# A change to a kernel

A Trainium2 kernel in Tile. Each change is traced through the code before it is run; then its result is given, and at the end why.

## The inputs

From the reference program:

~~~python
D_MODEL = 2048
BATCH = 1
SEQ = 256
DEPTH = 1
CHUNK = 64
PLE_DIM = 256
DN_HEADS = 16
DN_HEAD_DIM = 128
DN_WIDTH = DN_HEADS * DN_HEAD_DIM
SHORT_CONV = 4
CONV_CH = D_MODEL
CONV_KERNEL = 31
N_BRANCHES = 2
EPS = 1e-6
IN_SIZES = (3 * DN_WIDTH,
            DN_WIDTH,
            DN_HEADS,
            DN_HEADS,
            2 * CONV_CH,
            CONV_CH,
            N_BRANCHES * D_MODEL)
IN_COLS = sum(IN_SIZES)
DEPTH_2 = 2
N_MEM = 256
N_A_LAYERS = DEPTH_2 // 2
N_B_LAYERS = DEPTH_2 - N_A_LAYERS
HEAD_DIM = 128
MIX_WIDTH = D_MODEL
MEM_HEADS = 4
MEM_WIDTH = MEM_HEADS * HEAD_DIM
BRANCH_WIDTH = MIX_WIDTH - MEM_WIDTH
POOL_WINDOWS = (2, 4, 8, 16)
N_POOL_GROUPS = len(POOL_WINDOWS)
POOL_GROUP = BRANCH_WIDTH // N_POOL_GROUPS
MOBA_HEADS = BRANCH_WIDTH // HEAD_DIM
MOBA_BLOCK = 256
MOBA_TOPK = 3
Q_CHUNK = 64
IN_WIDTH = 2 * BRANCH_WIDTH + 2 * MEM_WIDTH
DEEPNORM_ALPHA = (2 * DEPTH_2) ** 0.25
DEEPNORM_BETA = (8 * DEPTH_2) ** -0.25
LN_EPS = 1e-5
def setup_inputs(seed=0):
    out = dict(first_inputs(seed))
    for name, value in second_inputs(seed + 1).items():
        if name != "x":
            out[name + "_2"] = value
    return out
def setup_inputs(seed=0):
    import zlib
    import numpy as np
    out = dict(_drawn_inputs(seed))
    spreads = {}
    factors = {'b_gate': 8.0,
     'b_dw': 3.751,
     'ln_g': 2.9,
     'ln_b': 8.0,
     'pool_scale_2': 23.804,
     'g_dn_out': 2.844,
     'mem_2': 3.883,
     'w_mem_kv_2': 3.765}
    for name, (base, spread) in spreads.items():
        noise = np.random.default_rng([zlib.crc32(name.encode()), seed]).standard_normal(out[name].shape)
        drawn = base * np.exp(spread * noise) if base else spread * noise
        out[name] = __import__('jax').numpy.asarray(drawn.astype(out[name].dtype))
    for name, factor in factors.items():
        out[name] = (out[name] * factor).astype(out[name].dtype)
    return out
~~~

## The kernel

This version passes the check below. Parts that the changes do not touch are left out, as marked.

~~~python
import math
from contextlib import ExitStack
import concourse.bass as bass
import concourse.tile as tile
from concourse import mybir
from concourse.masks import make_identity
from concourse._compat import with_exitstack
F32 = mybir.dt.float32
F32R = mybir.dt.float32r
AF = mybir.ActivationFunctionType
OP = mybir.AluOpType
PSUM = bass.MemoryType.PSUM
DRAM = bass.MemoryType.DRAM
D = 2048
T = 256
KT = D // 128
NP = KT // 2
HEADS = 16
ALPHA = 4.0 ** 0.25
HSCALE = 128.0 ** -0.5
NTILES = 58
def R(ap):
    return ap.bitcast(F32R)
class Split:
    def __init__(self):
        self.h = [None] * NP
        self.l = [None] * NP
    def hi(self, kt):
        return R(self.h[kt // 2])[:, kt % 2, :]
    def lo(self, kt):
        return R(self.l[kt // 2])[:, kt % 2, :]
class Meter:
    def __init__(self, eng, cost):
        self.eng, self.cost, self.used = eng, cost, 0.0
    def __getattr__(self, name):
        f = getattr(self.eng, name)
        def g(*a, **k):
            o = k.get("out", a[0] if a else None)
            n = 1
            for d in o.shape[1:]:
                n *= d
            self.used += self.cost(name, n, a)
            return f(*a, **k)
        return g
def dve_cost(name, n, a):
    return 0.07 + 1.04e-3 * n
def pe_cost(name, n, a):
    if name == "transpose":
        return 0.107
    return max(n / 2400 + 0.0025, 0.06) if a[1].dtype == F32R else max(n / 600, 0.2)
class Unit:
    def __init__(self, src, a, b, need=(), native=False):
        self.src, self.a, self.b = src, a, b
        self.parts = [[], [], [], []]
        self.need = need
        self.native = native
        self.hook = None
@with_exitstack
def kernel_body(ctx: ExitStack, tc: tile.TileContext, I, out, dbg=None):
    nc = tc.nc
    PE, ACT, DVE = Meter(nc.tensor, pe_cost), nc.scalar, Meter(nc.vector, dve_cost)
    POOL, SP = nc.gpsimd, nc.sync
    cp = ctx.enter_context(tc.tile_pool(name="cp", bufs=1))
    sl = ctx.enter_context(tc.tile_pool(name="sl", bufs=3))
    wk = ctx.enter_context(tc.tile_pool(name="wk", bufs=NTILES))
    sm = ctx.enter_context(tc.tile_pool(name="sm", bufs=4))
    pm = ctx.enter_context(tc.tile_pool(name="pm", bufs=2, space=PSUM))
    px = ctx.enter_context(tc.tile_pool(name="px", bufs=6, space=PSUM))
    dr = ctx.enter_context(tc.tile_pool(name="dr", bufs=2, space=DRAM))
    ctx.enter_context(tc.manual_schedule())
    count = [0]
    def w(n="w"):
        count[0] += 1
        return wk.tile([128, 2, 256], F32, name=f"{n}_{count[0]}", tag="w")
    def small(cols):
        count[0] += 1
        return sm.tile([128, 32], F32, name=f"s_{count[0]}", tag="small", bufs=10)[:, 0:cols]
    def pside(shape):
        import sys as _s
        name = _s._getframe(1).f_code.co_name + str(_s._getframe(1).f_lineno)
        count[0] += 1
        n = 1
        for s in shape[1:]:
            n *= s
        t = px.tile([128, 512], F32, name=f"{name}_{count[0]}", tag="px")[:, 0:n]
        if len(shape) == 3:
            return t.rearrange("p (a b) -> p a b", a=shape[1])
        if len(shape) == 4:
            return t.rearrange("p (a b c) -> p a b c", a=shape[1], b=shape[2])
        return t
    ident = cp.tile([128, 128], F32)
    make_identity(nc, ident)
    ones = cp.tile([128, 1], F32)
    POOL.memset(ones, 1.0)
    triu = cp.tile([128, 128], F32)
    POOL.memset(triu, 1.0)
    POOL.affine_select(out=triu, in_=triu, pattern=[[1, 128]], compare_op=OP.is_ge, fill=0.0,
                       base=0, channel_multiplier=-1)
    strict = cp.tile([128, 128], F32)
    POOL.memset(strict, 1.0)
    POOL.affine_select(out=strict, in_=strict, pattern=[[-1, 128]], compare_op=OP.is_gt, fill=0.0,
                       base=0, channel_multiplier=1)
    pwr = cp.tile([128, 8], F32)
    POOL.memset(pwr[:, 0:4], -0.5)
    POOL.memset(pwr[:, 4:8], 0.5)
    def col(t, c):
        return t[:, c:c + 1]
    side, back = [], []
    ready = set()
    def start(g):
        side.append([g, 0])
    def step(lst, s):
        if s[1] > 0:
            s[1] -= 1
            return
        try:
            k = next(s[0])
            s[1] = (k or 1) - 1
        except StopIteration:
            lst.remove(s)
    def pump():
        DVE.used = max(DVE.used - 0.75 * PE.used, -1.5)
        PE.used = 0.0
        for s in list(side):
            step(side, s)
        for s in list(back):
            step(back, s)
    def wait_for(key):
        while key not in ready:
            yield
    def require(keys):
        for k in keys:
            n = 0
            while k not in ready:
                pump()
                n += 1
                assert n < 5000, k
    units = []
    LOADS, SPLITS = 5, 2
    def load(u):
        count[0] += 1
        u.raw = sl.tile([128, u.a, u.b], F32, name=f"raw_{count[0]}", tag="raw", bufs=4)
        if u is units[0]:
            SP.dma_start(u.raw[:, 0:4], u.src[:, 0:4])
            SP.dma_start(u.raw[:, 4:8], u.src[:, 4:8])
        else:
            SP.dma_start(u.raw, u.src)
    def split_part(u, half, which="hl"):
        if u.native:
            return
        if half == 0 and "h" in which:
            count[0] += 1
            u.wh = sl.tile([128, u.a, u.b], F32R, name=f"wh_{count[0]}", tag="wh", bufs=3)
            u.wl = sl.tile([128, u.a, u.b], F32R, name=f"wl_{count[0]}", tag="wl", bufs=3)
        n = u.a * u.b // 2
        raw, hi, lo = (x.rearrange("p a b -> p (a b)")[:, half * n:half * n + n]
                       for x in (u.raw, u.wh, u.wl))
        if "h" in which:
            ACT.activation(hi, raw, AF.Copy)
        if "l" in which:
            DVE.tensor_tensor(out=lo, in0=raw, in1=hi.bitcast(F32), op=OP.subtract)
            if half == 1:
                u.raw = None
    def run_units(first):
# ... lines 165 to 176 left out
        for n in range(n_all):
# ... lines 178 to 181 left out
            for q in range(4):
                if (n, q) in ((0, 3), (1, 1), (1, 3)):
                    load(units[4 + n * (q + 1) // 2])
                if n > 1 and q == 0 and n + LOADS < n_all:
                    load(units[n + LOADS])
                if n > 1 and n + SPLITS < n_all:
                    split_part(units[n + SPLITS], q // 2, "hl"[q % 2])
                for m, half, which in early.pop(4 * n + q, ()):
# ... lines 190 to 195 left out
    def spread(u, fs):
        n = -(-len(fs) // 4)
        for i, f in enumerate(fs):
            u.parts[i // n].append(f)
    def group(wt, c0, act, evac, key=(), row_major=False, each=None, hook=None, apart=False):
        box = {}
        for half in range(2):
# ... lines 203 to 209 left out
            for k in range(8):
                for i in range(2):
                    def f(u, k=k, i=i, half=half):
                        kt = half * 8 + k
                        first = kt == 0 and (i == 0 or apart)
                        last = kt == KT - 1 and (i == 1 or apart)
                        if first and apart:
                            box[i] = pside([128, 2, 256])
                        elif first:
                            count[0] += 1
                            t = pm.tile([128, 2, 256], F32, name=f"pm_{count[0]}", tag="pm")
                            box[0] = box[1] = t
                        ps = box[i][:, i, :]
                        if row_major:
                            xh = act.hi(kt)[:, i * 128:(i + 1) * 128]
                            xl = act.lo(kt)[:, i * 128:(i + 1) * 128]
                            PE.matmul(ps, xh, u.wh[:, k, :], start=first, stop=False,
                                      skip_group_check=True)
                            PE.matmul(ps, xh, u.wl[:, k, :], start=False, stop=False,
                                      skip_group_check=True)
                            PE.matmul(ps, xl, u.wh[:, k, :], start=False, stop=last,
                                      skip_group_check=True)
                        else:
                            s = slice(i * 128, (i + 1) * 128)
                            PE.matmul(ps, u.wh[:, k, s], act.hi(kt), start=first, stop=False,
                                      skip_group_check=True)
                            PE.matmul(ps, u.wh[:, k, s], act.lo(kt), start=False, stop=False,
                                      skip_group_check=True)
                            PE.matmul(ps, u.wl[:, k, s], act.hi(kt), start=False, stop=last,
                                      skip_group_check=True)
                        if last:
                            side.insert(0, [evac(box[i], i) if apart else evac(box[i]), 0])
                    fs.append(f)
            if apart and half:
                fs = fs[0::2] + fs[1::2]
            spread(u, fs)
            units.append(u)
    def split_act(dst, p, src):
        dst.h[p] = w("h")
        dst.l[p] = w("l")
        ACT.activation(R(dst.h[p]), src, AF.Copy)
        DVE.tensor_tensor(out=R(dst.l[p]), in0=src, in1=dst.h[p], op=OP.subtract)
    def split_late(dst, p, src, key):
        dst.h[p] = w("h")
        ACT.activation(R(dst.h[p]), src, AF.Copy)
        yield
        dst.l[p] = w("l")
        DVE.tensor_tensor(out=R(dst.l[p]), in0=src, in1=dst.h[p], op=OP.subtract)
        ready.add(key)
    def bcast_rows(cols, n):
        ps = pside([128, n, 128])
        for i in range(n):
            PE.transpose(ps[:, i, :], cols[:, i:i + 1].to_broadcast([128, 128]), ident)
        return ps
    def add_up(acc, src):
        if acc is not None:
            DVE.tensor_tensor(out=src, in0=acc, in1=src, op=OP.add)
        return src
    def channel_sums(acc):
        ps = pside([128, 2])
        for m in range(2):
            for i in range(2):
                PE.matmul(ps[:, m:m + 1], acc[:, i, m * 128:(m + 1) * 128], ones,
                          start=(i == 0), stop=(i == 1))
        return ps
    def rstd(dst, src, scale, eps):
        n = dst.shape[1]
        DVE.tensor_scalar(dst, src, scale, eps, op0=OP.mult, op1=OP.add)
        POOL.tensor_tensor(out=dst, in0=dst, in1=pwr[:, 0:n], op=OP.pow)
    def kview(ap):
        return ap.rearrange("(k p) c -> p k c", p=128)
    W_IN = kview(I["w_in"][0])
    W_A = kview(I["w_br_a"][0])
    W_B = kview(I["w_br_b"][0])
    W_O = kview(I["w_out"][0])
    W_PG = kview(I["w_ple_gate"][0])
    W_PP = kview(I["w_ple_proj"][0])
# ... lines 287 to 289 left out
    W_KVS = kview(I["w_kv_shared_2"])
    C_ZA, C_BA, C_GA, C_GB, C_ZB, C_G = 6144, 8192, 8224, 10272, 12320, 14368
    V1 = cp.tile([128, 128], F32)
    V2 = cp.tile([128, 77], F32)
    WC = cp.tile([128, 192], F32)
    WD = cp.tile([128, 496], F32)
    G_PRE, B_DW, LN_G, LN_B, G_POST, G_PLE, B_GATE = 0, 16, 32, 48, 64, 80, 96
    LN_G2, LN_B2, POOL_S, G_DN = 0, 32, 64, 76
    def rows(ap):
        return ap.rearrange("(c p) -> c p", p=128)
    def load_vectors1():
        t = w("v1")[:, 0, 0:128]
        r0 = 0
        for ap in (I["b_dw"][0], I["ln_g"][0], I["ln_b"][0], I["g_post"][0],
                   I["g_ple"][0], I["b_gate"][0]):
            n = ap.shape[0] // 128
            SP.dma_start(t[r0:r0 + n, :], rows(ap))
            r0 += n
        return t
    def put_vectors1(t):
        ps = pside([128, 128])
        PE.transpose(ps[:, 16:128], t[0:112], ident[0:112, 0:112])
        DVE.tensor_copy(V1[:, 16:64], ps[:, 16:64])
        DVE.tensor_scalar(V1[:, 64:128], ps[:, 64:128], 0.5, None, op0=OP.mult)
# ... lines 314 to 333 left out
        ps = pside([128, 512])
# ... lines 335 to 342 left out
        ps = pside([128, 512])
# ... lines 344 to 349 left out
    H = Split()
    def norm_in():
        xs, pss = [], {}
        def transposes(p):
            pss[p] = pside([128, 2, 256])
            for i in range(2):
                for m in range(2):
                    PE.transpose(pss[p][:, i, m * 128:(m + 1) * 128],
                                 xs[p][:, m, i * 128:(i + 1) * 128], ident)
        for p in range(NP):
            xs.append(w("x"))
            SP.dma_start(xs[p], token_pairs(I["x"][0], p))
            if p == 0:
                g = w("g")[0:16, 0, 0:128]
                ACT.dma_start(g, rows(I["g_pre"][0]))
        load(units[0])
        load(units[1])
        t1 = load_vectors1()
        ssq = small(16).rearrange("p (m k) -> p m k", m=2)
        for p in range(NP):
            junk = w("jk")
            ACT.activation(junk[:, 0], xs[p][:, 0], AF.Square, accum_out=ssq[:, 0, p:p + 1])
            DVE.scalar_tensor_tensor(junk[:, 1], xs[p][:, 1], 1.0, xs[p][:, 1], op0=OP.mult,
                                     op1=OP.mult, accum_out=ssq[:, 1, p:p + 1])
            if p == 0:
                ps = pside([128, 16])
                PE.transpose(ps, g, ident[0:16, 0:16])
                DVE.tensor_copy(V1[:, 0:16], ps)
            if p < 4:
                transposes(p)
        r = small(2)
        DVE.tensor_reduce(out=r, in_=ssq, op=OP.add, axis=mybir.AxisListType.X)
        rstd(r, r, 1.0 / D, 1e-6)
        ps = bcast_rows(r, 2)
        rb = w("rb")[:, 0]
        ACT.activation(rb, ps.rearrange("p a b -> p (a b)"), AF.Copy)
        for n in range(NP + 1):
            if n in (0, 1, 3, 5):
                split_part(units[n // 3], (n + 1) // 2 % 2, "h")
            if n > 0:
                p = n - 1
                H.l[p] = w("l")
                DVE.tensor_tensor(out=R(H.l[p]), in0=xs[p], in1=H.h[p], op=OP.subtract)
            if n < NP:
                for i in range(2):
                    DVE.scalar_tensor_tensor(xs[n][:, i], pss[n][:, i], col(V1, G_PRE + 2 * n + i),
                                             rb, op0=OP.mult, op1=OP.mult)
                del pss[n]
                H.h[n] = w("h")
                ACT.activation(R(H.h[n]), xs[n], AF.Copy)
                if n + 4 < NP:
                    transposes(n + 4)
            if n in (0, 2, 4, 6):
                split_part(units[n // 4], n // 2 % 2, "l")
            if n > 0:
                yield
        put_vectors1(t1)
        ready.add("h7")
    gs = cp.tile([128, 2, HEADS], F32)
    bet = cp.tile([128, 2, HEADS], F32)
    ekend = cp.tile([128, HEADS], F32)
    egc1 = cp.tile([128, HEADS], F32)
    def decays():
        raw = w("wba").rearrange("p a b -> p (a b)").rearrange("p (k c) -> p k c", c=32)
        SP.dma_start(raw, W_IN[:, :, C_BA:C_BA + 32])
        cst = w("abc").rearrange("p a b -> p (a b)")
        SP.dma_start(cst[:, 0:16], I["a_log"][0:1, :].to_broadcast([128, 16]))
        SP.dma_start(cst[:, 16:32], I["dt_bias"][0:1, :].to_broadcast([128, 16]))
        yield from wait_for("h7")
        wh = w("wbah").rearrange("p a b -> p (a b)").rearrange("p (k c) -> p k c", c=32)
        wl = w("wbal").rearrange("p a b -> p (a b)").rearrange("p (k c) -> p k c", c=32)
        ACT.activation(R(wh), raw, AF.Copy)
        DVE.tensor_tensor(out=R(wl), in0=raw, in1=wh, op=OP.subtract)
        yield 2
        ps = pside([128, 256])
        for kt in range(KT):
            PE.matmul(ps[0:32], R(wh)[:, kt], H.hi(kt), start=(kt == 0), stop=False)
            PE.matmul(ps[0:32], R(wh)[:, kt], H.lo(kt), start=False, stop=False)
            PE.matmul(ps[0:32], R(wl)[:, kt], H.hi(kt), start=False, stop=(kt == KT - 1))
            if kt % 4 == 3:
                yield
        ba = w("ba")[0:32, 0]
        ACT.activation(ba, ps[0:32], AF.Copy)
        yield
        ps = pside([128, 2, 32])
        for m in range(2):
            PE.transpose(ps[:, m], ba[:, m * 128:(m + 1) * 128], ident[0:32, 0:32])
        yield
        q = [cst[:, 64 + 32 * i:96 + 32 * i].rearrange("p (c h) -> p c h", c=2) for i in range(6)]
        ACT.activation(bet, ps[:, :, 0:16], AF.Tanh, scale=0.5)
        DVE.tensor_tensor(out=q[0], in0=ps[:, :, 16:32],
                          in1=cst[:, None, 16:32].to_broadcast([128, 2, 16]), op=OP.add)
        DVE.tensor_scalar(bet, bet, 0.5, 0.5, op0=OP.mult, op1=OP.add)
        DVE.scalar_tensor_tensor(q[1], q[0], -1.0, q[0], op0=OP.mult, op1=OP.max)
        ACT.activation(cst[:, 32:48], cst[:, 0:16], AF.Exp)
        ACT.activation(q[1], q[1], AF.Exp, scale=-1.0)
        yield
        DVE.tensor_scalar(q[2], q[1], 2.0, None, op0=OP.add)
        DVE.reciprocal(q[2], q[2])
        DVE.tensor_tensor(out=q[2], in0=q[1], in1=q[2], op=OP.mult)
        DVE.tensor_tensor(out=q[3], in0=q[2], in1=q[2], op=OP.mult)
        DVE.tensor_scalar(q[4], q[3], 1.0 / 17.0, None, op0=OP.mult)
        for d in (15, 13, 11, 9, 7, 5, 3):
            DVE.scalar_tensor_tensor(q[4], q[4], 1.0 / d, q[3], op0=OP.add, op1=OP.mult)
        DVE.scalar_tensor_tensor(q[4], q[4], 1.0, q[2], op0=OP.add, op1=OP.mult)
        DVE.tensor_scalar(q[0], q[0], 0.0, None, op0=OP.max)
        DVE.scalar_tensor_tensor(q[4], q[4], 2.0, q[0], op0=OP.mult, op1=OP.add)
        DVE.scalar_tensor_tensor(gs, q[4], -1.0,
                                 cst[:, None, 32:48].to_broadcast([128, 2, 16]),
                                 op0=OP.mult, op1=OP.mult)
        yield 5
        ps = pside([128, 2, 16])
        PE.matmul(ps[:, 0], strict, gs[:, 0], start=True, stop=True)
        PE.matmul(ps[:, 1], triu, gs[:, 1], start=True, stop=True)
        ACT.activation(ekend, ps[:, 0], AF.Exp)
        ACT.activation(egc1, ps[:, 1], AF.Exp)
        ready.add("gs")
    DT, ER = {}, {}
    def decay_tables(quads, key):
        yield from wait_for("gs")
        for qd in quads:
            lms = []
            for pr in (2 * qd, 2 * qd + 1):
                lm = w("lm").rearrange("p a b -> p (a b)").rearrange("p (e j) -> p e j", e=4)
                for e in range(4):
                    h, c = 2 * pr + e // 2, e % 2
                    ACT.activation(lm[:, e], strict, AF.Copy, scale=gs[:, c, h:h + 1])
                lms.append(lm)
            yield 3
            pss = []
            for i in range(2):
                ps = pside([128, 4, 128])
                for e in range(4):
                    PE.matmul(ps[:, e], lms[i][:, e], triu, start=True, stop=True)
                pss.append(ps)
            pe = pside([128, 4, 128])
            for e in range(4):
                h = 4 * qd + e
                PE.matmul(pe[:, e], gs[:, 1, h:h + 1].to_broadcast([128, 128]), triu,
                          start=True, stop=True)
            er = w("er").rearrange("p a b -> p (a b)").rearrange("p (e j) -> p e j", e=4)
            for i in range(2):
                dt = w("dt").rearrange("p a b -> p (a b)").rearrange("p (e j) -> p e j", e=4)
                ACT.activation(dt, pss[i], AF.Exp)
                POOL.affine_select(out=dt, in_=dt, pattern=[[0, 4], [1, 128]],
                                   compare_op=OP.is_ge, fill=0.0, base=0, channel_multiplier=-1)
                DT[2 * qd + i] = dt
            ACT.activation(er, pe, AF.Exp)
            ER[qd] = er
            yield
        ready.add(key)
    KQ, VT = {}, {}
    def conv4(ps, ct, dsts):
        yield from wait_for("vec2")
        acc = w("acc")
        for i in range(2):
            ACT.activation(acc[:, i], ps[:, i], AF.Copy, scale=col(WC, 3 * 48 + ct + i))
        for s in (1, 2, 3):
            for i in range(2):
                DVE.scalar_tensor_tensor(acc[:, i, s:], ps[:, i, 0:T - s],
                                         col(WC, (3 - s) * 48 + ct + i), acc[:, i, s:],
                                         op0=OP.mult, op1=OP.add)
            yield
        if len(dsts) == 1:
            ACT.activation(dsts[0], acc, AF.Silu)
        else:
            for i in range(2):
                ACT.activation(dsts[i], acc[:, i], AF.Silu)
    def ev_q(pr):
        def f(ps):
            for h in (2 * pr, 2 * pr + 1):
                KQ[h] = w("kq")
            yield from conv4(ps, 2 * pr, [KQ[2 * pr + i][:, 1] for i in range(2)])
        return f
    def ev_k(pr):
        def f(ps):
            yield from conv4(ps, 16 + 2 * pr, [KQ[2 * pr + i][:, 0] for i in range(2)])
        return f
    def ev_v(pr):
        def f(ps):
            VT[pr] = w("vt")
            yield from conv4(ps, 32 + 2 * pr, [VT[pr]])
            start(delta_a(pr))
        return f
    UQ, VR, OA = {}, {}, {}
    hs = cp.tile([128, 8, 16], F32)
    BATCHES = ((0, 1, 2), (3, 4), (5, 6, 7))
    batch_of = {pr: i for i, b in enumerate(BATCHES) for pr in b}
    scr = [dr.tile([16 * len(b), 1024], F32, name=f"scr_{i}", tag=f"scr{i}", bufs=1)
           for i, b in enumerate(BATCHES)]
    scr2 = [dr.tile([2, 16 * len(b), 512], F32, name=f"scr2_{i}", tag=f"scr2{i}", bufs=1)
            for i, b in enumerate(BATCHES)]
    def dn(pr, what):
        o = {"nsu": 0, "sqs": 4, "eq": 8}[what]
        return hs[:, pr, o:o + 4].rearrange("p (h c) -> p h c", h=2)
    def delta_a(pr):
# ... lines 546 to 550 left out
        k0 = w("k0")
        for e, h in enumerate(hh):
            pk = pside([128, 2, 2, 128])
            for k in range(2):
# ... lines 555 to 569 left out
        DVE.tensor_tensor(out=kes, in0=nsu[:, :, 0], in1=ekend[:, 2 * pr:2 * pr + 2], op=OP.mult)
        POOL.tensor_tensor(out=hs[:, pr, 4:8], in0=t[:, 0].rearrange("p h c -> p (h c)"),
                           in1=pwr[:, 4:8], op=OP.pow)
        yield from wait_for(f"dt{pr // 2}")
        yield
        for e, h in enumerate(hh):
            pg = pside([128, 2, 2, 128])
            for c in range(2):
# ... lines 578 to 580 left out
            for c in range(2):
                DVE.scalar_tensor_tensor(
                    UQ[h][:, c], pg[:, c], nsu[:, e, c:c + 1],
                    DT[pr][:, 2 * e + c][:, None, :].to_broadcast([128, 2, 128]),
                    op0=OP.mult, op1=OP.mult)
            yield
            ACT.activation(KQ[h][:, 0, 0:128], k0[:, 0, e * 128:(e + 1) * 128], AF.Copy,
                           scale=kes[:, e:e + 1])
            POOL.tensor_tensor(out=KQ[h][:, 1, 128:256], in0=KQ[h][:, 1, 128:256],
                               in1=ER[pr // 2][:, h % 4], op=OP.mult)
        yield
        for e, h in enumerate(hh):
            bt = batch_of[pr]
            hb = h - 2 * BATCHES[bt][0]
# ... lines 595 to 604 left out
        for e in range(2):
            for c in range(2):
                ACT.activation(VR[pr][:, e, c], pv[:, 2 * e + c], AF.Copy, scale=sqs[:, e, c:c + 1])
        del VT[pr], DT[pr]
        if pr % 2:
# ... lines 610 to 613 left out
    amat = cp.tile([128, 1024], F32)
    POOL.memset(amat, 0.0)
    PB = {}
    def invert(bt):
        for pr in BATCHES[bt]:
# ... lines 619 to 625 left out
        pmat = pf.rearrange("p (j k) -> p j k", k=16)
        POOL.memset(pf, 0.0)
        for q in range(2):
            POOL.memset(pf[64 * q:64 * q + 64, 16 * q:512:33], 1.0)
        yield 4
        a3 = amat.rearrange("p (j i) -> p j i", j=32)
        for i in range(31, 0, -1):
            k = i // 2
            t = tmat[:, 0:i * (16 - k)].rearrange("p (j k) -> p j k", j=i)
            DVE.tensor_tensor(out=t, in0=a3[:, 0:i, i:i + 1].to_broadcast([128, i, 16 - k]),
                              in1=pmat[:, i:i + 1, k:].to_broadcast([128, i, 16 - k]), op=OP.mult)
            DVE.tensor_tensor(out=pmat[:, 0:i, k:], in0=pmat[:, 0:i, k:], in1=t, op=OP.add)
            yield
# ... lines 639 to 647 left out
        for pr in BATCHES[bt]:
            start(delta_b(pr))
            yield 10
    def delta_b(pr):
        hh = (2 * pr, 2 * pr + 1)
        bt = batch_of[pr]
        yield from wait_for(f"db{pr - 2}" if pr > 1 else "gs")
        P = w("P").rearrange("p a b -> p (a b)").rearrange("p (e j) -> p e j", e=4)
        POOL.memset(P, 0.0)
        e0 = 4 * (pr - BATCHES[bt][0])
        yield
# ... lines 659 to 663 left out
        ps = pside([128, 4, 128])
# ... lines 665 to 667 left out
        PT = w("PT").rearrange("p a b -> p (a b)").rearrange("p (e j) -> p e j", e=4)
        ACT.activation(PT, ps, AF.Copy)
        yield
        ps = pside([128, 4, 128])
# ... lines 672 to 676 left out
        ps = pside([128, 4, 2, 32])
# ... lines 678 to 681 left out
        PT = None
# ... lines 683 to 726 left out
        P = pt = None
        po = pside([128, 2, 2, 128])
        for e in range(2):
            u = UQ[hh[e]]
            PE.matmul(po[:, e, 0], y[:, 0, e], u[:, 0, 1], start=True, stop=True)
            PE.matmul(po[:, e, 1], s1[e], KQ[hh[e]][:, 1, 128:256], start=True, stop=False)
            PE.matmul(po[:, e, 1], y[:, 1, e], u[:, 1, 1], start=False, stop=True)
        y = s1 = u = None
        del VR[pr]
# ... lines 736 to 741 left out
        ps = pside([128, 4, 128])
# ... lines 743 to 751 left out
        DVE.scalar_tensor_tensor(r2, r[:, 4:8], 1.0 / 128, hs[:, pr, 8:12], op0=OP.mult, op1=OP.add)
        POOL.tensor_tensor(out=r2, in0=r2, in1=pwr[:, 0:4], op=OP.pow)
        yield 2
        ps = bcast_rows(r2, 4)
# ... lines 756 to 760 left out
    UB = {}
    def ev_glu_b(p):
        def f(ps):
            UB[p] = w("ub")
            ACT.activation(UB[p], ps, AF.Tanh, scale=0.5)
            yield
        return f
    def ev_glu_a(p):
        def f(ps):
            DVE.scalar_tensor_tensor(UB[p], UB[p], 1.0, ps, op0=OP.add, op1=OP.mult)
            ready.add(f"u{p}")
            yield
        return f
    def conv31():
        yield from wait_for("vec2")
        for p in range(NP):
            yield from wait_for(f"u{p}")
            u, acc = UB[p], w("cv")
            for i in range(2):
                ct = 2 * p + i
                ACT.activation(acc[:, i], u[:, i], AF.Identity, scale=col(WD, 30 * 16 + ct),
                               bias=col(V1, B_DW + ct))
            yield
# ... lines 784 to 792 left out
    def norm_u():
        yield
        acc = w("su")
        DVE.tensor_tensor(out=acc, in0=UB[0], in1=UB[1], op=OP.add)
        for p in range(2, NP):
            DVE.tensor_tensor(out=acc, in0=acc, in1=UB[p], op=OP.add)
            yield
        yield from layer_norm(UB, 1e-6, put_u, acc)
    def put_u(p, t):
        for i in range(2):
            c = 2 * p + i
            ACT.activation(t[:, i], t[:, i], AF.Silu, scale=col(V1, LN_G + c), bias=col(V1, LN_B + c))
        ready.add(f"ub{p}")
        yield from ()
    def layer_norm(ts, eps, put, acc):
        yield
        ps = channel_sums(acc)
# ... lines 810 to 816 left out
        for p in range(NP):
            DVE.tensor_tensor(out=ts[p], in0=ts[p], in1=pb[:, None, :].to_broadcast([128, 2, 256]),
                              op=OP.subtract)
            yield
            sq.append(w("sq"))
            ACT.activation(sq[-1], ts[p], AF.Square)
            if p:
# ... lines 824 to 829 left out
        ps = channel_sums(acc)
# ... lines 831 to 836 left out
        for p in range(NP):
            DVE.tensor_tensor(out=ts[p], in0=ts[p], in1=pb[:, None, :].to_broadcast([128, 2, 256]),
                              op=OP.mult)
            yield
# ... lines 841 to 843 left out
    OG, UG, M, GB = Split(), Split(), {}, {}
    def ev_z(src, p, key, dst, name):
        def f(ps):
            z = w("z")
            ACT.activation(z, ps, AF.Silu)
            ps = None
            yield from wait_for(key)
            DVE.tensor_tensor(out=z, in0=z, in1=src[p], op=OP.mult)
            del src[p]
            yield
            yield from split_late(dst, p, z, f"{name}{p}")
        return f
    def ev_gate(p, br, dst):
        def f(ps):
            t = w("gt")
            for i in range(2):
                ACT.activation(t[:, i], ps[:, i], AF.Tanh, scale=0.5,
                               bias=col(V1, B_GATE + 16 * br + 2 * p + i))
            dst[p] = t
            yield
        return f
    def ev_ya(p):
        def f(ps):
            DVE.scalar_tensor_tensor(M[p], M[p], 1.0, ps, op0=OP.add, op1=OP.mult)
            yield
        return f
    MX = Split()
    def ev_yb(p):
        def f(ps):
            g = GB.pop(p)
            DVE.scalar_tensor_tensor(g, g, 1.0, ps, op0=OP.add, op1=OP.mult)
            DVE.tensor_tensor(out=g, in0=g, in1=M.pop(p), op=OP.add)
            yield
            yield from split_late(MX, p, g, f"m{p}")
        return f
    def token_pairs(src, p):
        return src.rearrange("(m q) c -> q m c", m=2)[:, :, p * 256:(p + 1) * 256]
    def load_pairs(src, p):
        t = w("ld")
        ACT.dma_start(t, token_pairs(src, p))
        return t
    def pair_t(t):
        ps = pside([128, 2, 256])
        for i in range(2):
            for m in range(2):
                PE.transpose(ps[:, i, m * 128:(m + 1) * 128], t[:, m, i * 128:(i + 1) * 128], ident)
        return ps
    XT = {}
# ... lines 892 to 905 left out
    def mem_t(dst, key):
        ld = {}
        for p in range(NP + 2):
            if p < NP:
                ld[p] = load_pairs(I["mem_2"][0], p)
            yield 2
            if p >= 2:
                ps = pair_t(ld.pop(p - 2))
                yield
                split_act(dst, p - 2, ps)
        ready.add(key)
    st = {}
    TP, X1, X1S, E = {}, {}, Split(), {}
    def ev_out(p):
        def f(ps):
            sq = w("sq")
            ACT.activation(sq, ps, AF.Square, scale=0.5)
            TP[p] = w("tp")
            for i in range(2):
                ACT.activation(TP[p][:, i], ps[:, i], AF.Copy, scale=col(V1, G_POST + 2 * p + i))
            yield
            st["a"] = add_up(st.get("a"), sq)
            if p == NP - 1:
                start(residual1())
        return f
    def residual1():
        r = small(2)
        yield
        ps = channel_sums(st.pop("a"))
# ... lines 935 to 940 left out
        for p in range(NP):
            t = TP.pop(p)
            DVE.tensor_tensor(out=t, in0=t, in1=pb[:, None, :].to_broadcast([128, 2, 256]), op=OP.mult)
            DVE.tensor_tensor(out=XT[p], in0=XT[p], in1=t, op=OP.add)
            yield
            X1[p] = XT.pop(p)
            yield from split_late(X1S, p, X1[p], f"x1_{p}")
    PS = Split()
    def load_p():
        ld = w("p")
        ACT.dma_start(ld, I["p"][0, 0].rearrange("(m q) c -> q m c", m=2))
        yield 3
        ps = pair_t(ld)
        yield
        split_act(PS, 0, ps)
        ready.add("p")
    def ple_units():
        for half in range(2):
            u = Unit(W_PP[:, :, half * 1024:(half + 1) * 1024], 2, 1024, ("p",))
            for q in range(4):
                def f(u, q=q, half=half):
                    p = 4 * half + q
                    count[0] += 1
                    ps = pm.tile([128, 2, 256], F32, name=f"pm_{count[0]}", tag="pm")
                    for k in range(2):
                        for i in range(2):
                            s = slice(q * 256 + i * 128, q * 256 + (i + 1) * 128)
                            PE.matmul(ps[:, i], u.wh[:, k, s], PS.hi(k), start=(k == 0 and i == 0),
                                      stop=False, skip_group_check=True)
                            PE.matmul(ps[:, i], u.wh[:, k, s], PS.lo(k), start=False,
                                      stop=False, skip_group_check=True)
                            PE.matmul(ps[:, i], u.wl[:, k, s], PS.hi(k), start=False,
                                      stop=(k == 1 and i == 1), skip_group_check=True)
                    def ev():
                        E[p] = w("e")
                        ACT.activation(E[p], ps, AF.Copy)
                        yield
                    side.insert(0, [ev(), 0])
                u.parts[q].append(f)
            units.append(u)
    X2S = Split()
    def ev_ple(p):
        def f(ps):
            th = w("th")
            ACT.activation(th, ps, AF.Tanh, scale=0.5)
            ps = None
            DVE.scalar_tensor_tensor(E[p], th, 1.0, E[p], op0=OP.add, op1=OP.mult)
            yield
            ACT.activation(th, E[p], AF.Square, scale=0.5)
            yield
            st["b"] = add_up(st.get("b"), th)
            if p == NP - 1:
                start(residual2())
# ... lines 994 to 997 left out
        ps = channel_sums(st.pop("b"))
# ... lines 999 to 1011 left out
    MT = [Split(), Split()]
    MK, MV = [{}, {}], [{}, {}]
    def ev_copy(dst, key, name):
        def f(ps):
            t = w(name)
            ACT.activation(t, ps, AF.Copy)
            dst[key] = t
            ready.add(f"{name}{key}")
            yield
        return f
    def mem_groups(i, which):
        for g in which:
            if g < 2:
                group(W_KV2[i], g * 256, MT[i], ev_copy(MK[i], g, f"mk{i}_"), (f"mt{i}",))
            else:
                group(W_KV2[i], g * 256, MT[i], ev_copy(MV[i], g - 2, f"mv{i}_"), (f"mt{i}",),
                      row_major=True)
    def attend(q, k, v, causal, dst):
# ... lines 1030 to 1032 left out
        for e in range(2):
            ps = pside([128, 2, 256])
            PE.matmul(ps[:, 0, 0:n0], q[:, e, 0:128], k[:, e, 0:n0], start=True, stop=True)
            PE.matmul(ps[:, 1], q[:, e, 128:256], k[:, e], start=True, stop=True)
            pss.append(ps)
        yield
        mx, sums = small(4), small(4)
        for e in range(2):
            pr, ps = w("pr"), pss[e]
            prs.append(pr)
            if causal is not None:
                DVE.tensor_tensor_reduce(out=pr[:, 0, 0:128], in0=ps[:, 0, 0:128],
                                         in1=causal[:, 128:256], scale=1.0, scalar=-3e38, op0=OP.add,
                                         op1=OP.max, accum_out=mx[:, 2 * e:2 * e + 1])
                DVE.tensor_tensor_reduce(out=pr[:, 1], in0=ps[:, 1], in1=causal, scale=1.0,
                                         scalar=-3e38, op0=OP.add, op1=OP.max,
                                         accum_out=mx[:, 2 * e + 1:2 * e + 2])
# ... lines 1050 to 1055 left out
        for e in range(2):
            for m in range(2):
                n, c = (256 if m else n0), 2 * e + m
                ACT.activation(prs[e][:, m, 0:n], pss[e][:, m, 0:n], AF.Exp, scale=HSCALE,
                               bias=mx[:, c:c + 1], accum_out=sums[:, c:c + 1])
        yield
# ... lines 1062 to 1070 left out
        for e in range(2):
            pt = pside([128, 4, 128])
            for n, (kk, m) in enumerate(blocks):
                PE.transpose(pt[:, n], prs[e][:, m, kk * 128:(kk + 1) * 128], ident)
            pss[e] = pt
        yield
        for e in range(2):
            pT = w("pT").rearrange("p a b -> p (a b)")
            ACT.activation(pT[:, 0:nb], pss[e].rearrange("p a b -> p (a b)")[:, 0:nb], AF.Copy)
            pTs.append(pT)
        yield 2
        po = pside([128, 2, 256])
        for e in range(2):
            s = slice(e * 128, (e + 1) * 128)
            if causal is not None:
                PE.matmul(po[:, e, 0:128], v[:, 0, s], pTs[e][:, 0:128], start=True, stop=True)
                PE.matmul(po[:, e, 128:256], v[:, 0, s], pTs[e][:, 128:256], start=True, stop=False)
                PE.matmul(po[:, e, 128:256], v[:, 1, s], pTs[e][:, 256:384], start=False, stop=True)
            else:
                PE.matmul(po[:, e], v[:, 0, s], pTs[e][:, 0:256], start=True, stop=False)
                PE.matmul(po[:, e], v[:, 1, s], pTs[e][:, 256:512], start=False, stop=True)
        yield
        ACT.activation(dst, po, AF.Copy, scale=0.5)
    MQ, MO = [{}, {}], [{}, {}]
    def mem_attention(i):
        for g in range(2):
            yield from wait_for(f"mk{i}_{g}")
            yield from wait_for(f"mv{i}_{g}")
            yield from wait_for(f"mq{i}_{g}")
            MO[i][g] = w("mo")
            yield from attend(MQ[i][g], MK[i][g], MV[i][g], None, MO[i][g])
            del MQ[i][g], MK[i][g], MV[i][g]
            ready.add(f"mo{i}_{g}")
    rc = cp.tile([128, 16], F32)
    for i in range(16):
        POOL.memset(rc[:, i:i + 1], 1.0 / (i + 1))
    BR, PL = {}, {}
    def ev_branch(p):
        def f(ps):
# ... lines 1110 to 1113 left out
            for i in range(2):
# ... lines 1115 to 1123 left out
                DVE.tensor_scalar(src[:, wd:], src[:, wd:], 1.0 / wd, None, op0=OP.mult)
                DVE.tensor_tensor(out=u[:, i], in0=src, in1=u[:, i], op=OP.subtract)
                yield 2
            BR[p] = u
            ready.add(f"br{p}")
        return f
    def pool_units():
        for g in range(4):
# ... lines 1132 to 1134 left out
            for j in range(3):
                def f(u, j=j, g=g):
                    count[0] += 1
                    ps = pm.tile([128, 2, 256], F32, name=f"pm_{count[0]}", tag="pm")[:, 0]
# ... lines 1139 to 1142 left out
                    def ev():
                        c = 3 * g + j
                        if c % 2 == 0 or c // 2 not in PL:
                            PL[c // 2] = w("pl")
                        ACT.activation(PL[c // 2][:, c % 2], ps, AF.Copy, scale=col(V2, POOL_S + c))
                        if c % 2:
                            ready.add(f"pl{c // 2}")
                        yield
                    side.insert(0, [ev(), 0])
                u.parts[j].append(f)
            units.append(u)
    X3 = [Split(), Split()]
    def ev_swish(src, sp, key, i, p):
        def f(ps):
            th = w("th")
            ACT.activation(th, ps, AF.Tanh, scale=0.5)
            yield
            DVE.scalar_tensor_tensor(th, th, 1.0, ps, op0=OP.add, op1=OP.mult)
            ps = None
            yield from wait_for(key)
            DVE.tensor_tensor(out=th, in0=th, in1=src[sp], op=OP.mult)
            del src[sp]
            yield
            yield from split_late(X3[i], p, th, f"x3{i}_{p}")
# ... lines 1167 to 1185 left out
    def norm1():
        yield from layer_norm(T1, 1e-5, put_h1, st.pop("c"))
    def put_h1(p, t):
        for i in range(2):
            c = 2 * p + i
            ACT.activation(t[:, i], t[:, i], AF.Identity, scale=col(V2, LN_G2 + c),
                           bias=col(V2, LN_B2 + c))
        yield from split_late(H1, p, t, f"h1_{p}")
    KK, VV, AT = {}, {}, {}
    def ev_q2(g):
        def f(ps):
            q = w("q2")
            ACT.activation(q, ps, AF.Copy)
            start(heads2(g, q))
            yield
        return f
    def causal_mask():
        t = w("cm")[:, 0]
        POOL.memset(t, 0.0)
        POOL.affine_select(out=t[:, 128:256], in_=t[:, 128:256], pattern=[[-1, 128]],
                           compare_op=OP.is_ge, fill=-1e30, base=0, channel_multiplier=1)
        return t
    def heads2(g, q):
        yield from wait_for(f"kk{g}")
        yield from wait_for(f"vv{g}")
        if g:
            yield from wait_for(f"at{g - 1}")
        AT[g] = w("at")
        if g == 0:
            st["cm"] = causal_mask()
        yield from attend(q, KK[g], VV[g], st["cm"], AT[g])
        del KK[g], VV[g]
        ready.add(f"at{g}")
    bn = cp.tile([128, 2, NP, 6], F32)
    fin = cp.tile([128, 2, 16], F32)
    sel = cp.tile([5, 2], F32)
    OG2, GBC, GB5 = {}, {}, {}
    def last_vectors():
        g, b = I["ln_g_2"][1:2, :], I["ln_b_2"][1:2, :]
        POOL.memset(sel, 1.0)
        for r in (1, 4):
            POOL.affine_select(out=sel[:, 0:1], in_=sel[:, 0:1], pattern=[[0, 1]],
                               compare_op=OP.not_equal, fill=0.0, base=-r, channel_multiplier=1)
        POOL.memset(fin, 1.0)
        for j in range(4):
            s = slice(j * 512, (j + 1) * 512)
            GBC[j] = w("gbc").rearrange("p a b -> p (a b)")
            SP.dma_start(GBC[j], g[:, s].to_broadcast([128, 512]))
            GB5[j] = w("gb5").rearrange("p a b -> p (a b)")[0:5]
            SP.dma_start(GB5[j][0:3], g[:, s].to_broadcast([3, 512]))
            SP.dma_start(GB5[j][3:5], b[:, s].to_broadcast([2, 512]))
        yield 4
        DVE.tensor_scalar(sel[:, 1:2], sel[:, 0:1], -1.0, 1.0, op0=OP.mult, op1=OP.add)
        for j in range(4):
# ... lines 1240 to 1242 left out
            yield 2
            DVE.tensor_tensor(out=src, in0=src, in1=hi, op=OP.subtract)
            DVE.tensor_scalar(hi, hi, sel[:, 0:1], None, op0=OP.mult)
            DVE.scalar_tensor_tensor(R(lo), src, sel[:, 1:2], hi, op0=OP.mult, op1=OP.add)
            GB5[j] = lo
        ready.add("lastv")
    def resid2():
        yield 4
        for p in range(NP):
            ps = pside([128, 2, 256])
            for m in range(2):
                for i in range(2):
                    PE.transpose(ps[:, m, i * 128:(i + 1) * 128], T1[p][:, i, m * 128:(m + 1) * 128],
                                 ident)
            yield
            ACT.activation(T1[p], ps, AF.Copy, scale=ALPHA)
            yield
            ready.add(f"rs{p}")
    def ev_last(p):
        def f(ps, only=None):
# ... lines 1263 to 1277 left out
    def finish(m):
# ... lines 1279 to 1282 left out
        DVE.tensor_tensor(out=t, in0=t, in1=GBC[3][:, 256:512], op=OP.mult)
        DVE.scalar_tensor_tensor(nm, mv[:, 0:1], -1.0, r, op0=OP.mult, op1=OP.mult)
        DVE.tensor_copy(R(row[:, 0:2]), nm.to_broadcast([128, 2]))
        DVE.tensor_tensor(out=R(row[:, 2:3]), in0=nm, in1=row[:, 0:1], op=OP.subtract)
        ps = pside([128, 128])
        PE.transpose(ps[0:5], row, ident)
# ... lines 1289 to 1298 left out
    warm = small(1)
    ACT.activation(warm, ones, AF.Square)
    start(decay_tables([0, 1], "dt0"))
    def also(a, b):
        yield from wait_for(a)
        ready.add(b)
    start(also("dt0", "dt1"))
    for qd in (2, 3):
        def later(qd=qd):
            yield from wait_for(f"da{2 * qd - 2}")
            yield from decay_tables([qd], f"dt{qd}")
        start(later())
    def glu(p):
        group(W_IN, C_GB + 256 * p, H, ev_glu_b(p))
        group(W_IN, C_GA + 256 * p, H, ev_glu_a(p))
    back.append([conv31(), 0])
    for pr in range(8):
        group(W_IN, 256 * pr, H, ev_q(pr))
# ... lines 1317 to 1334 left out
    def prepare1():
        start(reload_x("xt"))
        start(load_p())
        start(mem_t(MT[0], "mt0"))
# ... lines 1339 to 1377 left out
_INS = ['x', 'p', 'g_pre', 'w_in', 'b_gate', 'w_conv_qkv', 'a_log', 'dt_bias', 'g_dn_out', 'w_dw',
# ... lines 1379 to 1381 left out
_OUTS = [((1, 256, 2048), 'float32')]
def kernel(**inputs):
# ... lines 1384 to 1387 left out
    from concourse.bass_utils import run_bass_kernel_spmd as _run
    nc = _bacc.Bacc("TRN2", target_bir_lowering=False, num_devices=1)
    arrays, ins, outs = {}, {}, []
    for name in _INS:
        a = _np.ascontiguousarray(inputs[name])
        arrays[f"in_{name}_dram"] = a
        ins[name] = nc.dram_tensor(f"in_{name}_dram", a.shape, _mybir.dt.from_np(a.dtype),
                                   kind="ExternalInput").ap()
    for i, (shape, dtype) in enumerate(_OUTS):
        dt = _mybir.dt.from_np(_np.dtype(dtype))
        outs.append(nc.dram_tensor(f"out_{i}_dram", shape, dt, kind="ExternalOutput").ap())
# ... lines 1399 to 1403 left out
~~~

## The check

Each version is built for the chip and then run in the instruction-level simulator with its race detector on. The run must end, and the outputs must be finite and agree with the reference within bounds. A version can fail by a data race, a semaphore race, a deadlock, NaN or inf, wrong values, a read of memory that it has not written, or a refusal by the build. The simulator fills memory that was never written with NaN and refuses most reads of bytes that still belong to an earlier tile. Tile gives a tile its slot at its first write; tiles of one tag take their slots in the order in which the code first writes them, while other ready work may be reordered; a deadlock over slots is found when the kernel is built.

## Change 1, to the kernel above

~~~diff
--- before.py
+++ after.py
@@ -18,7 +18,7 @@
 HEADS = 16
 ALPHA = 4.0 ** 0.25
 HSCALE = 128.0 ** -0.5
-NTILES = 58
+NTILES = 57
 def R(ap):
     return ap.bitcast(F32R)
 class Split:
@@ -90,13 +90,14 @@
         return t
     ident = cp.tile([128, 128], F32)
     make_identity(nc, ident)
-    ones = cp.tile([128, 1], F32)
-    POOL.memset(ones, 1.0)
+    ones_r = cp.tile([128, 128], F32R)
+    POOL.memset(ones_r, 1.0)
+    ones = ones_r.bitcast(F32)[:, 0:1]
     triu = cp.tile([128, 128], F32)
     POOL.memset(triu, 1.0)
     POOL.affine_select(out=triu, in_=triu, pattern=[[1, 128]], compare_op=OP.is_ge, fill=0.0,
                        base=0, channel_multiplier=-1)
-    strict = cp.tile([128, 128], F32)
+    strict = cp.tile([128, 128], F32R)
     POOL.memset(strict, 1.0)
     POOL.affine_select(out=strict, in_=strict, pattern=[[-1, 128]], compare_op=OP.is_gt, fill=0.0,
                        base=0, channel_multiplier=1)
@@ -407,6 +408,8 @@
         ready.add("h7")
     gs = cp.tile([128, 2, HEADS], F32)
     bet = cp.tile([128, 2, HEADS], F32)
+    gh = cp.tile([128, 2, HEADS], F32R)
+    gl = cp.tile([128, 2, HEADS], F32)
     ekend = cp.tile([128, HEADS], F32)
     egc1 = cp.tile([128, HEADS], F32)
     def decays():
@@ -457,9 +460,13 @@
         DVE.scalar_tensor_tensor(gs, q[4], -1.0,
                                  cst[:, None, 32:48].to_broadcast([128, 2, 16]),
                                  op0=OP.mult, op1=OP.mult)
-        yield 5
+        yield
+        ACT.activation(gh, gs, AF.Copy)
+        yield
+        DVE.tensor_tensor(out=gl, in0=gs, in1=gh.bitcast(F32), op=OP.subtract)
+        yield 3
         ps = pside([128, 2, 16])
-        PE.matmul(ps[:, 0], strict, gs[:, 0], start=True, stop=True)
+        PE.matmul(ps[:, 0], strict.bitcast(F32), gs[:, 0], start=True, stop=True)
         PE.matmul(ps[:, 1], triu, gs[:, 1], start=True, stop=True)
         ACT.activation(ekend, ps[:, 0], AF.Exp)
         ACT.activation(egc1, ps[:, 1], AF.Exp)
@@ -468,25 +475,32 @@
     def decay_tables(quads, key):
         yield from wait_for("gs")
         for qd in quads:
-            lms = []
+            mhs, mls = [], []
             for pr in (2 * qd, 2 * qd + 1):
-                lm = w("lm").rearrange("p a b -> p (a b)").rearrange("p (e j) -> p e j", e=4)
+                mh, ml = w("mh"), w("ml")
+                mhs.append(mh)
+                mls.append(ml)
                 for e in range(4):
-                    h, c = 2 * pr + e // 2, e % 2
-                    ACT.activation(lm[:, e], strict, AF.Copy, scale=gs[:, c, h:h + 1])
-                lms.append(lm)
+                    ACT.activation(R(mh[:, e // 2, e % 2 * 128:e % 2 * 128 + 128]), triu, AF.Copy,
+                                   scale=gh.bitcast(F32)[:, e % 2, 2 * pr + e // 2:2 * pr + e // 2 + 1])
+                g = gl[:, :, 2 * pr:2 * pr + 2].rearrange("p c h -> p h c")
+                for c in range(2):
+                    DVE.tensor_tensor(out=R(ml[:, :, c * 128:c * 128 + 128]),
+                                      in0=triu[:, None, :].to_broadcast([128, 2, 128]),
+                                      in1=g[:, :, c:c + 1].to_broadcast([128, 2, 128]), op=OP.mult)
             yield 3
             pss = []
             for i in range(2):
                 ps = pside([128, 4, 128])
-                for e in range(4):
-                    PE.matmul(ps[:, e], lms[i][:, e], triu, start=True, stop=True)
+                PE.matmul(ps, strict, R(mhs[i]), start=True, stop=False)
+                PE.matmul(ps, strict, R(mls[i]), start=False, stop=True)
                 pss.append(ps)
             pe = pside([128, 4, 128])
-            for e in range(4):
-                h = 4 * qd + e
-                PE.matmul(pe[:, e], gs[:, 1, h:h + 1].to_broadcast([128, 128]), triu,
-                          start=True, stop=True)
+            for i in range(2):
+                for n, x in enumerate((mhs[i], mls[i])):
+                    PE.matmul(pe[:, 2 * i:2 * i + 2], ones_r, R(x)[:, :, 128:256],
+                              start=(i == 0 and n == 0), stop=(i == 1 and n == 1),
+                              skip_group_check=True)
             er = w("er").rearrange("p a b -> p (a b)").rearrange("p (e j) -> p e j", e=4)
             for i in range(2):
                 dt = w("dt").rearrange("p a b -> p (a b)").rearrange("p (e j) -> p e j", e=4)
~~~

### Trace

1. Hunks in the diff's order.
- Hunk 1: `NTILES` 58 to 57, so tag "w" of pool `wk` has one slot fewer.
- Hunk 2: `ones` becomes column 0 of a new [128,128] F32R tile `ones_r`, written by `POOL.memset`. `strict` becomes F32R, written by `POOL.memset` and `POOL.affine_select`.
- Hunk 3: new `cp` tiles `gh` (F32R) and `gl` (F32), each [128,2,16].
- Hunk 4: `decays` splits `gs` into `gh` and `gl`; `yield 5` becomes 1+1+3; `strict` is read through `bitcast(F32)`.
- Hunk 5: `decay_tables` takes `mh` and `ml` per pair in place of `lm`. The `ps` and `pe` matmuls (tag "px") are rewritten in float32r.

2. Space. One "w" slot is 2·256·4 = 2048 B per partition, and it is freed. `ones_r` adds 512 − 32 = 480 B, `gh` and `gl` add 128 B each, 736 B in all. SBUF use falls by about 1.3 KiB. `pside` is still called three times per quad, so PSUM use is unchanged.

3. Values of `ps`. Old: out[a,b] = Σ_k lm[k,a]·triu[k,b], with lm[k,a] = strict[k,a]·g[k]. `strict` is 1 where k − a > 0 and `triu` is 1 where b − k ≥ 0, so the sum runs over a < k ≤ b. New: out[a,(e,b)] = Σ_k strict[k,a]·mh[k,(e,b)], with mh = triu[k,b]·gh[k], plus the same with `gl`. The range of k is the same and gh + gl = gs up to the rounding of the low part. Both forms give one table.

4. Index check. Old: `h, c = 2 * pr + e // 2, e % 2`, at flat column e·128. New `mh[:, e // 2, e % 2 * 128:...]` starts at (e//2)·256 + (e%2)·128: e=0 gives 0, e=1 128, e=2 256, e=3 384. The scale is `gh[:, e % 2, 2 * pr + e // 2]`, the same c and h. For pr=7, e=3 the head is 15, the last legal one. For `ml`, `g` is [p, h, c] over heads 2pr and 2pr+1, and `ml[:, :, c * 128:c * 128 + 128]` takes `g[:, :, c]`, so ml[:, h, c-block] matches `mh`. The four activations cover all 512 columns of `mh`, and the two multiplies cover all 512 of `ml`, before the matmuls read them.

5. Accumulation in `ps`. The output is 4·128 = 512 fp32 columns, one whole bank. `start=True` on the first matmul clears the bits and writes all 512 columns; the second adds. The moving operand has 512 elements per partition, which is the maximum. Its shape is [128,2,256] against an output view of [128,4,128]; the element counts and the flat order agree, and the Trainium skill does not say whether the builder wants equal dims. That stays a small open risk of refusal.

6. Accumulation in `pe`. Does the second group land on stale bits? Trip i=0,n=0 has `start=True`, writes columns 0:256 and clears the bits of the whole bank on all four quadrants (M = 128). The Trainium skill, "PSUM — Partial Sum Buffer", states that a later matmul without the start flag overwrites where the bit is clear and adds where it is set, provided the groups use disjoint columns. Trip i=0,n=1 adds on 0:256. Trip i=1,n=0 finds 256:512 clear and overwrites. Trip i=1,n=1 adds. Matmuls complete in program order on TensorE, and `skip_group_check=True` is given. The sums are clean.

7. Values of `pe`. Old: pe[a,e,b] = Σ_k gs[k,1,4qd+e]·triu[k,b]. New: `ones_r` times `R(x)[:, :, 128:256]`, the c=1 blocks, for heads 2pr+j with pr = 2qd+i, so head 4qd + 2i + j at slot 2i + j. For qd=3, i=1, j=1 that is head 15 at slot 3, as `ER[pr // 2][:, h % 4]` expects.

8. Writers before readers. `gh` is written whole by `ACT.activation(gh, gs, AF.Copy)` and `gl` whole by the subtract, both ahead of `ready.add("gs")`, and `decay_tables` opens with `wait_for("gs")`. Tile therefore sees the writes traced first and orders the reads behind them. The yields in `decays` still total 5 pumps, so "gs" is ready at the same step. `ones` is read by `channel_sums` and `warm` after the memset of the full tile; 1.0 is exact under any rounding.

9. Operand legality. Every float32r matmul operand has a float32r writer: `strict` and `ones_r` by POOL into F32R tiles, `mh` through `R(...)` on ACT, `ml` through `R(...)` on DVE. Both operands of each new matmul are F32R, and the fp32 matmul in `decays` pairs `strict.bitcast(F32)` with fp32 `gs`. POOL touches SBUF only. All new DVE inputs start at partition 0. The scale is a [128,1] fp32 pointer. New in kind are a POOL memset and an `affine_select` on an F32R tile; the Trainium skill does not say whether the builder accepts them, so this is the second risk of refusal. The other use of `strict`, the `lm` activation, is removed and took no manual wait with it.

10. Precision. `triu` holds 0 or 1, so `mh` repeats the rounded `gh` exactly and `ml` rounds only the remainder. This is the same two-part split as in `split_act`, with an exact 0/1 partner, so the exponent sums keep near-fp32 accuracy.

11. Slots of tag "w". Per quad the old code held 2 `lm` tiles until the matmuls, then `er` and 2 `dt`. The new code holds 4 until the `pe` matmuls. Do `dt` and `er` need a slot while the four are held? The matmuls that release the four depend only on them, on constants and on "px" slots, so they free first, unless TensorE is blocked earlier in its order. At those moments demand is up by 2 and supply down by 1. For quads 0 and 1 the moment is early, when H (16 tiles) and a few KQ and VT tiles live, well under 57. Quads 2 and 3 run after `da2` and `da4`, with more live. The peak of the whole kernel depends on run_units, delta_a, delta_b and invert, which are partly left out, so the count cannot be formed.

12. Schedule side effects. The `Meter` totals change with the new DVE and PE work; no printed line branches on `used`, and any use lies in lines left out.

13. Weighing. Indices, ranges, PSUM bits and write order all close on printed lines, and no fault is certain. The possible faults, in the order met: a refusal over the F32R POOL writes or the differing operand dims, then a slot deadlock at 57 slots. Neither is shown by the printed code. The riskiest new access is the `pe` matmul at i=1, n=0 without a start, closed by `start=(i == 0 and n == 0)` clearing the whole bank. The forecast is a pass, with real doubt on slots and on the build.

Verdict before the run: it passes the check (chance of passing: 62 in 100).

### Result

The version was refused by the build.

~~~text
AssertionError: memset: ap has dtype dt.float32r, which MEMSET cannot write (the compiler back end fails NEFF generation with NCC_IXCG864, an ISA check); memset a float32 bitcast of the access pattern instead, ap.bitcast(dt.float32), which fills it with the constant's float32 bits (a float32r matmul truncates the low 12 mantissa bits of whatever the tile holds)
  line 1414, in kernel: kernel_body(tc, ins, outs[0])
  line 94, in kernel_body: POOL.memset(ones_r, 1.0)
~~~

## Trying a fix

Step 9 raised this as a risk. `MEMSET` cannot write `dt.float32r`: line 94 is `POOL.memset(ones_r, 1.0)`. `POOL.memset(strict, 1.0)` repeats the slip. Both need float32 bitcasts; `strict` also takes its `affine_select` in float32, then a float32r `ACT` copy for the matmuls.

~~~diff
--- before.py
+++ after.py
@@ -92,5 +92,5 @@
     make_identity(nc, ident)
     ones_r = cp.tile([128, 128], F32R)
-    POOL.memset(ones_r, 1.0)
+    POOL.memset(ones_r.bitcast(F32), 1.0)
     ones = ones_r.bitcast(F32)[:, 0:1]
     triu = cp.tile([128, 128], F32)
@@ -99,7 +99,8 @@
                        base=0, channel_multiplier=-1)
     strict = cp.tile([128, 128], F32R)
-    POOL.memset(strict, 1.0)
-    POOL.affine_select(out=strict, in_=strict, pattern=[[-1, 128]], compare_op=OP.is_gt, fill=0.0,
-                       base=0, channel_multiplier=1)
+    POOL.memset(strict.bitcast(F32), 1.0)
+    POOL.affine_select(out=strict.bitcast(F32), in_=strict.bitcast(F32), pattern=[[-1, 128]],
+                       compare_op=OP.is_gt, fill=0.0, base=0, channel_multiplier=1)
+    ACT.activation(strict, strict.bitcast(F32), AF.Copy)
     pwr = cp.tile([128, 8], F32)
     POOL.memset(pwr[:, 0:4], -0.5)
~~~

Both memsets now write float32, as the message asks, and 0 and 1 keep their bits in either form. The added copy uses an already accepted kind of float32r write and takes no new tile. Later refusals may have been hidden: the `ps` matmul pairs [128,4,128] with [128,2,256], and 57 slots of tag "w" may deadlock. Those two doubts weigh more than the patched lines. Chance of passing: 68 in 100.

The patched version was refused by the build.

~~~text
DOES NOT COMPILE: [INTERNAL_ERROR] [NCC_INLA001] Unhandled exception with message: === BIR verification failed ===
Reason: Instruction output is consumed by FP32r matmult I-854 but is not rounded to FP32r
Instruction: I-89
Opcode: TensorScalarAffineSelect
Instruction Source: (TensorScalarAffineSelect: I-89)Source Kernel "kernel:"File "kernel.py",line 102
Output index: 0
Argument AP:
Access Pattern: [[128,128],[1,128]]
Offset: 0
Memory Location: {strict_87}@SB<0,18048>(128x512)#Internal DebugInfo: <strict_87||[128, 128]>
[cut]
~~~

### A second try, on top of the first

The first try's cause was right and the memset refusal is gone, but its patch fell short. The build now reaches BIR verification. It reports I-89, `TensorScalarAffineSelect`, source line 102, whose output in `strict_87` feeds FP32r matmult I-854 without rounding. That output is the `affine_select` which the patch moved to `strict.bitcast(F32)`. The `ACT.activation` after it rewrites all of `strict`, yet in the same location, and that did not satisfy the verifier; the backtrace is cut. Its float32r readers are the two `PE.matmul(ps, strict, ...)` calls. They can take a tile that only a rounding instruction writes, as `split_part` gives with `u.raw` and `u.wh`. So `strict` becomes float32 again for the mask and the fp32 matmul in `decays`, and `strict_r` holds the `ACT` copy. `ones_r` is written only by the memset form that the first message names, so it stays.

~~~diff
--- before.py
+++ after.py
@@ -98,9 +98,10 @@
     POOL.affine_select(out=triu, in_=triu, pattern=[[1, 128]], compare_op=OP.is_ge, fill=0.0,
                        base=0, channel_multiplier=-1)
-    strict = cp.tile([128, 128], F32R)
-    POOL.memset(strict.bitcast(F32), 1.0)
-    POOL.affine_select(out=strict.bitcast(F32), in_=strict.bitcast(F32), pattern=[[-1, 128]],
-                       compare_op=OP.is_gt, fill=0.0, base=0, channel_multiplier=1)
-    ACT.activation(strict, strict.bitcast(F32), AF.Copy)
+    strict = cp.tile([128, 128], F32)
+    POOL.memset(strict, 1.0)
+    POOL.affine_select(out=strict, in_=strict, pattern=[[-1, 128]], compare_op=OP.is_gt, fill=0.0,
+                       base=0, channel_multiplier=1)
+    strict_r = cp.tile([128, 128], F32R)
+    ACT.activation(strict_r, strict, AF.Copy)
     pwr = cp.tile([128, 8], F32)
     POOL.memset(pwr[:, 0:4], -0.5)
@@ -468,5 +469,5 @@
         yield 3
         ps = pside([128, 2, 16])
-        PE.matmul(ps[:, 0], strict.bitcast(F32), gs[:, 0], start=True, stop=True)
+        PE.matmul(ps[:, 0], strict, gs[:, 0], start=True, stop=True)
         PE.matmul(ps[:, 1], triu, gs[:, 1], start=True, stop=True)
         ACT.activation(ekend, ps[:, 0], AF.Exp)
@@ -494,6 +495,6 @@
             for i in range(2):
                 ps = pside([128, 4, 128])
-                PE.matmul(ps, strict, R(mhs[i]), start=True, stop=False)
-                PE.matmul(ps, strict, R(mls[i]), start=False, stop=True)
+                PE.matmul(ps, strict_r, R(mhs[i]), start=True, stop=False)
+                PE.matmul(ps, strict_r, R(mls[i]), start=False, stop=True)
                 pss.append(ps)
             pe = pside([128, 4, 128])
~~~

The float32r matmuls now read `strict_r`, whose only writer is a rounding copy, and 0 and 1 survive it exactly. The new tile takes 512 B of the 1312 B per partition that the change freed. Reaching BIR verification suggests that the unequal matmul dims and the 57 slots got through building. What remains is a similar complaint about the memset of `ones_r`, and the values. Chance of passing: 85 in 100.

The patched version passed the check.

The run confirms that the build accepts the float32 bitcast memset of `ones_r`, and `strict_r` written by the `ACT` copy; the patched version was not run on a chip. The patch cures the fault for the check. It gives up 512 B per partition and the single `strict` tile, and keeps the float32r tables. Whether an `affine_select` may write a float32r tile was never tried.

## Why change 1 failed

The deciding rule comes from the builder's message: a memset may not write an access pattern of dtype float32r. In the passing kernel `ones` and `strict` were F32 tiles, which kept their memsets legal.

The second refusal shows another rule, met by the first try's patch and not by the change itself. The output of an `affine_select` that feeds a float32r matmul has to be rounded to float32r, and a later rounding copy into the same tile did not satisfy the verifier. A separate F32R tile, written by `ACT.activation` from the finished F32 mask, does. The memset of `ones_r` through a float32 bitcast passed without such a copy, so the verifier treats the two writers differently.

On a chip. The build refuses this version, so no program exists and nothing reaches a chip.

The trace in hindsight. Step 9 reached the line but left it open as "the second risk of refusal". Its opening, "Every float32r matmul operand has a float32r writer: `strict` and `ones_r` by POOL", counted the refused write as support for legality. Step 13 listed this refusal first among the possible faults, then named the `pe` matmul as the riskiest access and forecast a pass, although no line closed the memset question.

The printed code gave a warning. Every printed memset in the passing kernel whose tile is declared on a printed line targets an F32 tile (the declaration of `pf` is left out), and its printed float32r writes come from `ACT.activation` or from DVE instructions other than memset.

The other doubts were not faults: the differing operand dims of step 5 and the 57 slots of step 11 stand in the patched version, which passed. The other half of step 9's doubt, an `affine_select` that writes an F32R tile, stays untested. Step 8 took "the memset of the full tile" as the writer of `ones`, and that is the refused call.

To carry over. When a change retypes a tile to float32r, check every instruction that writes it against that dtype. The builder refuses a memset on a float32r access pattern, and a writer and dtype pair that no line shows to be legal stays an open refusal that weighs against a pass. For a constant such as 1.0, whose low 12 mantissa bits are zero, a memset through a float32 bitcast of the float32r tile passed here. Where an `affine_select` in float32 builds the values for a float32r matmul, round the finished float32 tile into a separate float32r tile.
